# Attention layers and a product-key expert layer over 256 tokens

A Trainium2 kernel in raw Bass, and a series of changes to it. Each change is traced through the code, then its result is given.

Each phase opens its own `nc.Block()`, and inside it the engines are ordered only by counting semaphores and drains. `Projections` keeps two buffers of raw weights, splits each chunk into a high part (scalar engine) and a low part, multiplies both with `hT` into `u[b]` on the tensor engine, and applies Gelu. `route_phase` picks 16 experts for each of 8 heads and leaves two index rows and a gate row in `slots`. `spread_phase` takes 64 groups of `Q = 4` tokens: the vector engine builds selection matrices `a1[b]` and `a2[b]`, the tensor engine multiplies them into `gp[b]`, the scalar engine copies the result to `part[b]` and `spread`, and gpsimd multiplies `part[b]` into `early`, while chunks 36 to 51 are projected alongside. `experts_phase` then accumulates the weighted up-projections into `x`.

## The inputs

The reference program's inputs, by name, type and shape:

~~~text
x: float32 [1, 256, 1024]
attn_norm: float32 [1, 1024]
w_in: float32 [1, 1024, 3072]
q_norm_moba: float32 [1, 64]
k_norm_moba: float32 [1, 64]
q_norm_diff: float32 [1, 2, 64]
k_norm_diff: float32 [1, 2, 64]
lambda_q1: float32 [1, 64]
lambda_k1: float32 [1, 64]
lambda_q2: float32 [1, 64]
lambda_k2: float32 [1, 64]
moba_out_gain: float32 [1, 8, 64]
diff_out_gain: float32 [1, 4, 128]
w_out: float32 [1, 1024, 1024]
ffn_norm: float32 [1, 1024]
peer_query: float32 [1, 1024, 2048]
peer_sub_keys: float32 [1, 8, 2, 128, 128]
peer_down: float32 [1, 16384, 1024]
peer_up: float32 [1, 16384, 1024]
norm_gain_2: float32 [2, 1024]
a_w_in_2: float32 [1, 1024, 10240]
a_w_out_2: float32 [1, 1024, 1024]
a_q_gain_2: float32 [1, 3, 64]
a_k_gain_2: float32 [1, 3, 64]
t5_bias_2: float32 [48, 32]
b_w_in_2: float32 [1, 1024, 4096]
b_w_out_2: float32 [1, 1024, 1024]
b_q_gain_2: float32 [1, 64]
b_k_gain_2: float32 [1, 64]
b_rpb_2: float32 [1, 16, 15, 31]
~~~

## The kernel

This version passes the check below. Parts that the changes do not touch are left out, as marked.

~~~python
import math
from contextlib import ExitStack
import numpy as np
import concourse.bass as bass
from concourse import mybir
F32 = mybir.dt.float32
F32R = mybir.dt.float32r
U32 = mybir.dt.uint32
I32 = mybir.dt.int32
ALU = mybir.AluOpType
ACT = mybir.ActivationFunctionType
AX = mybir.AxisListType
P = 128
SEQ = 256
NT = SEQ // P
D = 1024
KD = D // P
HD = 64
EPS = 1e-6
MASKED = -1e30
LOWEST = -3.0e38
LAMBDA_INIT = 0.8 - 0.6 * math.exp(-0.3 * 0)
NKEYS = 128
HEADS_P = 8
TOPK = 16
SLOTS = HEADS_P * TOPK
EARLY = 36
LATE = 16
DILATIONS = ((128, 1), (512, 4), (2048, 16))
N_HEADS = 16
T5_BUCKETS = 32
GRID_W = 64
RPB_C = 31
REL_ROWS = 7
PAD_C = 127
SKEW = 384
ROOT_SEED = float(0x5F3759DF - 0x00400000 - (1 << 30))
def shape_constants():
# ... lines 39 to 58 left out
    def by_token(v):
        return np.ascontiguousarray(v.reshape(NT, P, HD).transpose(1, 0, 2)).astype(f)
    return {
# ... lines 62 to 68 left out
        "c_iota": np.tile(np.arange(P, dtype=f), (P, 1)),
# ... lines 70 to 72 left out
    def by_pair(w, blocks, pairs):
        return w.reshape(KD, P, blocks, pairs, P).transpose(3, 1, 0, 2, 4)
# ... lines 75 to 105 left out
COLUMNS = {"attn": 0, "ffn": KD, "mix_a": 2 * KD, "mix_b": 3 * KD, "q_a": 4 * KD, "k_a": 4 * KD + 3,
           "q_b": 4 * KD + 6, "k_b": 4 * KD + 7, "o_moba": 4 * KD + 8, "o_diff": 4 * KD + 12}
N_COLUMNS = 4 * KD + 16
N_ROWS = 4 * P + 4 * HD
def wait(eng, sem, value):
    if isinstance(value, int) and value <= 0:
        return
    eng.wait_ge(sem, value)
# ... lines 114 to 141 left out
def norm_phase(nc, name, x, gain, hT, ident, ahead=None):
    with ExitStack() as c:
        def sb(n, s, dt=F32):
            return c.enter_context(nc.sbuf_tensor(f"{name}_{n}", s, dt))
        def sem(n):
            return c.enter_context(nc.semaphore(f"{name}_{n}"))
# ... lines 148 to 151 left out
        pt = c.enter_context(nc.psum_tensor(f"{name}_pt", [P, 4, 4, P], F32))
# ... lines 153 to 157 left out
            def _(sp):
                ahead(sp)
        @block.scalar
        def _(act):
            act.activation(sq[:, 1, :], x[:, 1, :], ACT.Square, accum_out=ssum[:, 1:2]).then_inc(sum_ready, 1)
            act.wait_ge(root_ready, 1)
            act.activation(h[:, 1, :], x[:, 1, :], ACT.Copy, scale=r[:, 1:2]).then_inc(h_ready, 1)
            for n in range(2 * NT):
                t, b = n // 2, n % 2
                act.wait_ge(full_ready, n + 1)
                w = (slice(None), slice(4 * b, 4 * b + 4), slice(t * P, (t + 1) * P))
                act.activation(hT[0][w], full[w], ACT.Copy).then_inc(high_ready, 1)
        @block.tensor
        def _(pe):
            for t in range(NT):
                if t == 1:
                    pe.wait_ge(h_ready, 1)
                for k in range(KD):
                    if t == 0 and k == 0:
                        pe.wait_ge(root_ready, 2)
                    mm = pe.transpose(pt[:, 2 * t + k // 4, k % 4, :], h[:, t, k * P:(k + 1) * P], ident[:])
                    if k % 4 == 3:
                        mm.then_inc(turned, 1)
        @block.vector
        def _(dve):
            dve.tensor_tensor_reduce(sq[:, 0, :], x[:, 0, :], x[:, 0, :], 1.0, 0.0, ALU.mult, ALU.add, ssum[:, 0:1])
            dve.drain()
            dve.wait_ge(sum_ready, 1)
            inverse_root(dve, r[:], ssum[:], D, hm[:], a[:], b_[:])
            dve.tensor_copy(a[:], r[:]).then_inc(root_ready, 1)
            dve.tensor_scalar(h[:, 0, :], x[:, 0, :], r[:, 0:1], None, ALU.mult).then_inc(root_ready, 1)
            for n in range(2 * NT + 1):
                if n < 2 * NT:
                    t, b = n // 2, n % 2
                    dve.wait_ge(turned, n + 1)
                    dve.tensor_tensor(full[:, 4 * b:4 * b + 4, t * P:(t + 1) * P], pt[:, n, :, :],
                                      gain[:, 4 * b:4 * b + 4].unsqueeze(2).broadcast_to([P, 4, P]),
                                      ALU.mult).then_inc(full_ready, 1)
                if n > 0:
                    t, b = (n - 1) // 2, (n - 1) % 2
                    w = (slice(None), slice(4 * b, 4 * b + 4), slice(t * P, (t + 1) * P))
                    dve.wait_ge(high_ready, n)
                    dve.tensor_tensor(hT[1][w], full[w], hT[0][w].bitcast(F32), ALU.subtract)
class Pieces:
    def __init__(self, nc, ctx, name, groups, gated, own_gate, w_dram):
# ... lines 203 to 205 left out
        self.raw = [ctx.enter_context(nc.sbuf_tensor(f"{name}_raw{b}", [P, KD, 3 * P], F32)) for b in range(2)]
        self.landed = [[ctx.enter_context(nc.semaphore(f"{name}_landed{b}_{h}")) for h in range(2)] for b in range(2)]
        if own_gate:
            self.raw_gate = ctx.enter_context(nc.sbuf_tensor(f"{name}_gate", [P, KD, P], F32))
            self.gate_landed = ctx.enter_context(nc.semaphore(f"{name}_gate_landed"))
# ... lines 211 to 213 left out
    def load(self, sp, q, par, j):
        b = self.buffer(par, j)
        n = self.cols[j] // P
        for h in range(2):
            k = slice(KD // 2 * h, KD // 2 * (h + 1))
            sp.dma_start(self.raw[b][:, k, 0:self.cols[j]].rearrange("p k (n c) -> p k n c", n=n),
                         self.w[q][:, k, 3 * j:3 * j + n, :]).then_inc(self.landed[b][h], 16)
    def load_gate(self, sp, q):
        sp.dma_start(self.raw_gate[:], self.w[q][:, :, 3 * self.groups, :]).then_inc(self.gate_landed, 16)
# ... lines 223 to 251 left out
def attention_phase(nc, name, pieces, *, n_pairs, kinds, groups, hT, yT, cons, q_gain=None, k_gain=None,
# ... lines 253 to 268 left out
    KT = groups * NT
    W = 2 * SEQ if "diff" in kinds else groups * SEQ
# ... lines 271 to 278 left out
    def due(p, pb, s, stage):
        for kind in distinct:
            for item, at in enumerate(schedule[kind][2][stage]):
# ... lines 282 to 286 left out
                yield q, (pb - at // SLOTS_STEP) % 2, item
    def in_steps(eng, step):
        lo, hi = last_step + 1, n_pairs - 2
        if distinct == ["bias"] and hi - lo >= 3:
# ... lines 291 to 301 left out
    with ExitStack() as c:
        def sb(n, s, dt=F32):
            return c.enter_context(nc.sbuf_tensor(f"{name}_{n}", s, dt))
        def ps(n, s):
            return c.enter_context(nc.psum_tensor(f"{name}_{n}", s, F32))
        def sem(n):
            return c.enter_context(nc.semaphore(f"{name}_{n}"))
# ... lines 309 to 360 left out
        def _(sp):
# ... lines 362 to 367 left out
            def load_piece(q, qb, j):
                if isinstance(q, int) and q >= n_pairs:
                    return
                wait(sp, lows, (q * ring + j) * 2 - 2)
                pieces.load(sp, q, qb, j)
            def one(q, qb):
# ... lines 374 to 395 left out
        @block.gpsimd
        def _(pool):
            def low(q, qb, j, h):
                w = pieces.buffer(qb, j)
                k = slice(KD // 2 * h, KD // 2 * (h + 1))
                n = slice(0, pieces.cols[j])
                pool.wait_ge(highs, (q * ring + j) * 2 + h + 1)
                pool.tensor_tensor(wl[w][:, k, n], pieces.raw[w][:, k, n], wh[w][:, k, n].bitcast(F32),
                                   ALU.subtract).then_inc(lows, 1)
            def mask(q, j):
                pool.wait_ge(bias_in[j], q * 32 + 32)
                wait(pool, biased, before(q) - (2 if j == 0 else 0))
                pool.tensor_tensor(bias["tile"][j][:].rearrange("p (r c) -> p r c", c=GRID_W),
                                   bias["raw"][j][:].rearrange("p (r c) -> p r c", c=GRID_W),
                                   near[:].unsqueeze(1).broadcast_to([P, SKEW // GRID_W, GRID_W]),
                                   ALU.add).then_inc(bias_ready, 1)
            def step(p, pb):
                for s in range(SLOTS_STEP):
                    for q, qb, n in due(p, pb, s, "split"):
                        low(q, qb, n // 2, n % 2)
                    if own_gate:
                        for q, qb, _ in due(p, pb, s, "split_gate"):
                            pool.wait_ge(gate_high, q + 1)
                            pool.tensor_tensor(gl[:], pieces.raw_gate[:], gh[:].bitcast(F32), ALU.subtract).then_inc(gate_low, 1)
                        for q, qb, j in due(p, pb, s, "mask"):
                            mask(q, j)
            in_steps(pool, step)
        @block.tensor
        def _(pe):
# ... lines 425 to 432 left out
            def product(q, qb, i, part):
# ... lines 434 to 438 left out
                else:
                    b = pieces.buffer(qb, j)
                    pe.wait_ge(lows, (q * ring + j) * 2 + part * 2 // cut + 1)
                    w = (wh[b], wl[b])
                if part == 0:
# ... lines 444 to 474 left out
            def turn(q, u):
                if kind_of(q) == "diff":
                    pe.wait_ge(mixed, before(q) - before(kinds.index("diff")) + u + 1)
                else:
                    pe.wait_ge(probs, before(q) + u + 1)
# ... lines 480 to 522 left out
        def _(act):
            def high(q, qb, j, h):
                w = pieces.buffer(qb, j)
                act.wait_ge(pieces.landed[w][h], pieces.landed_before(q, qb, j) + 16)
                if h == 0:
                    back, jb = 0, j - 2
                    while jb < 0:
                        back, jb = back + 1, jb + ring
                    last = max(i for i in range(nch) if piece_of[i] == jb)
                    wait(act, products, (q - back) * nch + last + 1)
                k = slice(KD // 2 * h, KD // 2 * (h + 1))
                act.activation(wh[w][:, k, 0:pieces.cols[j]], pieces.raw[w][:, k, 0:pieces.cols[j]], ACT.Copy).then_inc(highs, 1)
            def evict(q, qb, i):
                src = pj[pj_of(qb, i)]
                act.wait_ge(products, q * nch + i + 1)
                if chunks[i] == "gate":
                    wait(act, silu_ready, q)
                    act.activation(eg[:], src[:, 0:SEQ], ACT.Exp, scale=-1.0).then_inc(eg_ready, 1)
                    return
                g, t = chunks[i]
                halves = src[:, 0:2 * P].rearrange("p (a c) -> p a c", a=4)
                wait(act, qkn_ready, q * groups + g)
                act.activation(sq[:, t], halves, ACT.Square)
                act.activation(qk[:, t], halves, ACT.Copy).then_inc(squares, 1)
                if i == 0:
                    wait(act, attended, before(q - 1))
                act.activation(vt[qb][:, t, g, :], src[:, 2 * P:3 * P], ACT.Copy).then_inc(evicted, 1)
            def keep_qk(q, qb, g):
                act.wait_ge(qk_turned, q * groups + g + 1)
# ... lines 552 to 554 left out
                if roped:
                    act.activation(tiled(qo), xp[:, :, 0, :], ACT.Copy)
                    act.activation(tiled(ko), xp[:, :, 1, :], ACT.Copy).then_inc(qk_ready, 1)
                else:
                    act.activation(tiled(qo), xp[:, :, 0, ::-1], ACT.Copy, scale=q_gain[:, g:g + 1])
                    act.activation(tiled(ko), xp[:, :, 1, :], ACT.Copy, scale=k_gain[:, g:g + 1]).then_inc(qk_ready, 1)
            def exp(q, qb, u):
                act.wait_ge(biased, before(q) + u + 1)
                if u == 0:
                    wait(act, out_taken, q - 1)
                for m in range(2 if kind_of(q) == "diff" else 1):
                    w = slice(m * SEQ, (m + 1) * SEQ) if roped else slice(0, W)
                    last = act.activation(pr[u % 2][:, w], pr[u % 2][:, w], ACT.Exp, bias=neg[:, u, m:m + 1],
                                          accum_out=tot[qb][:, u, m:m + 1])
                last.then_inc(probs, 1)
            def keep_turned(q, u):
                act.wait_ge(turned, before(q) + u + 1)
                wait(act, attended, before(q) + u - 1)
                act.activation(pts[u % 2][:], pt[:, 0:KT * P], ACT.Copy).then_inc(pts_ready, 1)
            def step(p, pb):
                for s in range(SLOTS_STEP):
# ... lines 576 to 585 left out
                    if own_gate:
                        for q, qb, _ in due(p, pb, s, "split_gate"):
                            act.wait_ge(pieces.gate_landed, q * 16 + 16)
                            wait(act, products, q * nch)
                            act.activation(gh[:], pieces.raw_gate[:], ACT.Copy).then_inc(gate_high, 1)
            in_steps(act, step)
        @block.vector
        def _(dve):
# ... lines 594 to 641 left out
            def output(q, qb):
# ... lines 643 to 652 left out
                else:
                    over = inv[:, :, 0].rearrange("p (j t) -> p t j", j=2).unsqueeze(3).broadcast_to([P, NT, 2, HD])
                    last = dve.tensor_tensor(ona[:].rearrange("p t (j c) -> p t j c", j=2),
                                             ot[:, 0, :].rearrange("p (t j c) -> p t j c", t=NT, j=2), over, ALU.mult)
                    last.then_inc(out_taken, 1)
                dve.drain()
                if not roped:
# ... lines 660 to 671 left out
            def keep_y(q, qb):
# ... lines 673 to 682 left out
                dve.drain()
            def gate(q, qb, i):
                dve.wait_ge(eg_ready, q + 1)
                dve.tensor_scalar(eg[:], eg[:], 1.0, None, ALU.add)
# ... lines 687 to 718 left out
def project_phase(nc, name, yT, wo, landed, x):
    with ExitStack() as c:
        wh = [c.enter_context(nc.sbuf_tensor(f"{name}_wh{b}", [P, D], F32R)) for b in range(2)]
        wl = [c.enter_context(nc.sbuf_tensor(f"{name}_wl{b}", [P, D], F32R)) for b in range(2)]
        acc = c.enter_context(nc.psum_tensor(f"{name}_acc", [P, 4, 512], F32))
        highs, lows, used, done = [c.enter_context(nc.semaphore(f"{name}_{n}")) for n in ("highs", "lows", "used", "done")]
        block = c.enter_context(nc.Block())
        @block.scalar
        def _(act):
            for k in range(KD):
                act.wait_ge(landed[k // 4], 16)
                wait(act, used, k - 1)
                act.activation(wh[k % 2][:], wo[:, k, :], ACT.Copy).then_inc(highs, 1)
        @block.tensor
        def _(pe):
            for k in range(KD):
                pe.wait_ge(lows, k + 1)
                for t in range(NT):
                    for h in range(2):
                        mm = three_passes(pe, acc[:, 2 * t + h, :], [v[:, k, t * P:(t + 1) * P] for v in yT],
                                          [v[k % 2][:, h * 512:(h + 1) * 512] for v in (wh, wl)], k == 0, k == KD - 1)
                        if k == KD - 1:
                            mm.then_inc(done, 1)
                if k < KD - 1:
                    mm.then_inc(used, 1)
        @block.vector
        def _(dve):
            for k in range(KD):
                dve.wait_ge(highs, k + 1)
                dve.tensor_tensor(wl[k % 2][:], wo[:, k, :], wh[k % 2][:].bitcast(F32), ALU.subtract).then_inc(lows, 1)
            for t in range(NT):
                for h in range(2):
                    dve.wait_ge(done, 2 * t + h + 1)
                    dve.tensor_tensor(x[:, t, h * 512:(h + 1) * 512], x[:, t, h * 512:(h + 1) * 512],
                                      acc[:, 2 * t + h, :], ALU.add)
def prepare_phase(nc, d, sbt, scratch, ahead):
    with ExitStack() as c:
        def sb(n, s, dt=F32):
            return c.enter_context(nc.sbuf_tensor(f"prep_{n}", s, dt))
        def sem(n):
            return c.enter_context(nc.semaphore(f"prep_{n}"))
# ... lines 760 to 768 left out
        pst = c.enter_context(nc.psum_tensor("prep_pst", [P, 512], F32))
        psr = c.enter_context(nc.psum_tensor("prep_psr", [P, 512], F32))
# ... lines 771 to 779 left out
        def _(sp):
            sp.dma_start(table[:], d["t5_bias"]).then_inc(table_in, 16)
            sp.dma_start(sbt["ident"][:], d["c_ident"]).then_inc(ident_in, 16)
            sp.dma_start(onehot[:], d["c_onehot"]).then_inc(table_in, 16)
            sp.dma_start(band[:], d["c_band"]).then_inc(table_in, 16)
            for dst, src in loads:
                sp.dma_start(dst, src).then_inc(loaded, 16)
            ahead(sp)
            sp.wait_ge(rows_ready, 1)
            sp.dma_start(scratch["rows"], rows[:]).then_inc(stored, 16)
            sp.wait_ge(stored, 32)
            sp.wait_ge(loaded, 16 * len(loads))
        @block.scalar
        def _(act):
            act.wait_ge(zeroed, 1)
            for h in range(N_HEADS):
                act.dma_start(pad[h * REL_ROWS:(h + 1) * REL_ROWS, 48:48 + RPB_C],
                              d["rpb"][h, 4:4 + REL_ROWS, :]).then_inc(rpb_in, 16)
            act.wait_ge(rpb_in, 16 * N_HEADS)
            act.dma_start(scratch["pad"].rearrange("h r c -> (h r) c"), pad[:]).then_inc(stored, 16)
            act.wait_ge(lsum_ready, 1)
            act.activation(lexp[:], lsum[:], ACT.Exp).then_inc(lexp_ready, 1)
        @block.gpsimd
        def _(pool):
            pool.memset(pad[:], 0.0).then_inc(zeroed, 1)
        @block.tensor
        def _(pe):
            pe.wait_ge(ident_in, 16)
            pe.wait_ge(table_in, 48)
            pe.transpose(pst[0:T5_BUCKETS, 0:3 * N_HEADS], table[:], sbt["ident"][0:48, 0:48]).then_inc(turned, 1)
            pe.wait_ge(tableT_ready, 1)
            pe.matmul(psr[0:3 * N_HEADS, :], tableT[:], onehot[:], start=True, stop=True).then_inc(rows_ps, 1)
        @block.vector
        def _(dve):
            dve.wait_ge(turned, 1)
            dve.tensor_copy(tableT[:], pst[0:T5_BUCKETS, 0:3 * N_HEADS]).then_inc(tableT_ready, 1)
            dve.wait_ge(rows_ps, 1)
            dve.tensor_tensor(rows[:], psr[0:3 * N_HEADS, :], band[:], ALU.add).then_inc(rows_ready, 1)
            dve.wait_ge(loaded, 16 * len(loads))
            g = sbt["rows"]
            lam0 = 4 * P
            for i in range(2):
                o = lam0 + 2 * i * HD
                dve.tensor_tensor_reduce(prod[:, i, :], g[:, o:o + HD], g[:, o + HD:o + 2 * HD], 1.0, 0.0, ALU.mult,
                                         ALU.add, lsum[:, i:i + 1])
            dve.drain()
            dve.tensor_scalar(g[:, 0:P], g[:, 0:P], HD ** -0.5, None, ALU.mult).then_inc(lsum_ready, 1)
            dve.tensor_scalar(g[:, 2 * P:3 * P], g[:, 2 * P:3 * P], HD ** -0.5, None, ALU.mult)
            cols = sbt["columns"]
            for k, n in (("q_a", 3), ("q_b", 1)):
                v = cols[:, COLUMNS[k]:COLUMNS[k] + n]
                dve.tensor_scalar(v, v, HD ** -0.5, None, ALU.mult)
            v = cols[:, COLUMNS["o_diff"]:COLUMNS["o_diff"] + 4]
            dve.tensor_scalar(v, v, 1.0 - LAMBDA_INIT, None, ALU.mult)
            dve.wait_ge(lexp_ready, 1)
            dve.tensor_tensor(ldif[:], lexp[:, 1:2], lexp[:, 0:1], ALU.subtract)
            dve.drain()
            dve.tensor_scalar(sbt["minus_lam"][:], ldif[:], LAMBDA_INIT, None, ALU.subtract)
class Projections:
    def __init__(self, nc, ctx, down, hT):
        self.down, self.hT = down, hT
        self.raw = [ctx.enter_context(nc.sbuf_tensor(f"down_raw{b}", [P, KD, P], F32)) for b in range(2)]
        self.high, self.low = [[ctx.enter_context(nc.sbuf_tensor(f"down_{n}{b}", [P, KD, P], F32R)) for b in range(2)]
                               for n in ("high", "low")]
        self.u = [ctx.enter_context(nc.psum_tensor(f"projection{b}", [P, 512], F32)) for b in range(2)]
        self.landed = [ctx.enter_context(nc.semaphore(f"down_landed{b}")) for b in range(2)]
        self.highs, self.lows, self.projected, self.done = [
            ctx.enter_context(nc.semaphore(n)) for n in ("down_highs", "down_lows", "projected", "gelu_done")]
    def load(self, sp, n, b):
        wait(sp, self.lows, n - 1)
        sp.dma_start(self.raw[b][:], self.down[n]).then_inc(self.landed[b], 16)
    def split_high(self, act, n, b):
        act.wait_ge(self.landed[b], (n - b) * 8 + 16)
        wait(act, self.projected, n - 1)
        act.activation(self.high[b][:], self.raw[b][:], ACT.Copy).then_inc(self.highs, 1)
    def split_low(self, eng, n, b):
        eng.wait_ge(self.highs, n + 1)
        eng.tensor_tensor(self.low[b][:], self.raw[b][:], self.high[b][:].bitcast(F32), ALU.subtract).then_inc(self.lows, 1)
    def project(self, pe, n, b):
        pe.wait_ge(self.lows, n + 1)
        wait(pe, self.done, n - 1)
        for k in range(KD):
            mm = three_passes(pe, self.u[b][:, 0:SEQ], [v[b][:, k, :] for v in (self.high, self.low)],
                              [v[:, k, :] for v in self.hT], k == 0, k == KD - 1)
        mm.then_inc(self.projected, 1)
    def gelu(self, act, n, b, into):
        act.wait_ge(self.projected, n + 1)
        act.activation(into, self.u[b][:, 0:SEQ], ACT.Gelu).then_inc(self.done, 1)
def over_chunks(eng, lo, hi, one):
    if lo == 0:
        one(0, 0)
        one(1, 1)
        lo = 2
    with eng.Fori(lo // 2, hi // 2) as i:
        for b in range(2):
            one(i * 2 + b, b)
def route_phase(nc, weights, hT, sbt, slots, raw, landed, early, proj):
    HP = 2 * HEADS_P
    NW = len(raw)
    with ExitStack() as c:
        def sb(n, s, dt=F32):
            return c.enter_context(nc.sbuf_tensor(f"route_{n}", s, dt))
        def ps(n, s):
            return c.enter_context(nc.psum_tensor(f"route_{n}", s, F32))
        def sem(n):
            return c.enter_context(nc.semaphore(f"route_{n}"))
        wh = [sb(f"wh{b}", [P, KD, P], F32R) for b in range(2)]
        wl = [sb(f"wl{b}", [P, KD, P], F32R) for b in range(2)]
        qh = [sb(f"qh{b}", [P, SEQ]) for b in range(2)]
        score = [sb(f"score{b}", [P, NT, P]) for b in range(2)]
        rest = sb("rest", [P, NT, P])
        best = sb("best", [P, NT, 2, 8])
        besti = sb("besti", [P, NT, 2, 8], U32)
        topv = sb("topv", [P, NT, HP, TOPK])
# ... lines 894 to 915 left out
        def _(sp):
            with sp.Fori(0, HP // NW - 1) as i:
                for b in range(NW):
                    sp.wait_ge(lows, i * NW + b + 1)
                    sp.wait_ge(s_ready, i * NW + b + 1)
                    sp.dma_start(raw[b][:], weights[i * NW + b + NW]).then_inc(landed[b], 16)
            over_chunks(sp, 2, EARLY + 2, lambda n, b: proj.load(sp, n, b))
        def steps(eng, one):
            rounds = HP // NW
            for b in range(NW):
                one(b, b, 0)
            with eng.Fori(1, rounds - 1) as i:
                for b in range(NW):
                    one(i * NW + b, b, i)
            for b in range(NW):
                one((rounds - 1) * NW + b, b, rounds - 1)
        @block.gpsimd
        def _(pool):
            def one(hp, b, i):
                pool.wait_ge(highs, hp + 1)
                pool.tensor_tensor(wl[b % 2][:], raw[b][:, 0:KD, :], wh[b % 2][:].bitcast(F32), ALU.subtract).then_inc(lows, 1)
            steps(pool, one)
            proj.split_low(pool, 0, 0)
            over_chunks(pool, 0, EARLY, lambda n, b: proj.split_low(pool, n + 1, 1 - b))
        @block.tensor
        def _(pe):
            def one(hp, b, i):
                pe.wait_ge(lows, hp + 1)
                wait(pe, q_kept, hp - 1)
                for k in range(KD):
                    mm = three_passes(pe, qp[b % 2][:, 0:SEQ], [v[b % 2][:, k, :] for v in (wh, wl)],
                                      [v[:, k, :] for v in hT], k == 0, k == KD - 1)
                mm.then_inc(q_ready, 1)
                if not isinstance(hp, int) or hp > 0:
                    scores_of(hp - 1, (b - 1) % NW)
            def scores_of(hp, b):
                pe.wait_ge(q_kept, hp + 1)
                wait(pe, s_kept, hp - 1)
                for t in range(NT):
                    mm = pe.matmul(sp_[b % 2][:, t * P:(t + 1) * P], qh[b % 2][:, t * P:(t + 1) * P], raw[b][:, KD, :],
                                   start=True, stop=True)
                mm.then_inc(s_ready, 1)
            steps(pe, one)
            scores_of(HP - 1, NW - 1)
            over_chunks(pe, 0, EARLY, lambda n, b: proj.project(pe, n, b))
            for n, src in enumerate((index[0], index[1], gate)):
                pe.wait_ge(cols_ready, n + 1)
                for t in range(NT):
                    pe.transpose(slots[:, n, t * P:(t + 1) * P], src[:, t, :], sbt["ident"][:])
        @block.scalar
        def _(act):
            def split(hp, b, i):
                act.wait_ge(landed[b], i * 16 + 16)
                wait(act, q_ready, hp - 1)
                act.activation(wh[b % 2][:], raw[b][:, 0:KD, :], ACT.Copy).then_inc(highs, 1)
            def one(hp, b, i):
                if isinstance(hp, int) and hp == 0:
                    split(0, 0, 0)
                if not isinstance(hp, int) or hp + 1 < HP:
                    nb = (b + 1) % NW
                    split(hp + 1, nb, i + (1 if nb == 0 else 0))
                act.wait_ge(q_ready, hp + 1)
                wait(act, s_ready, hp - 1)
                act.activation(qh[b % 2][:], qp[b % 2][:, 0:SEQ], ACT.Copy).then_inc(q_kept, 1)
            steps(act, one)
            def chunk(n, b):
                proj.split_high(act, n + 1, 1 - b)
                proj.gelu(act, n, b, early[:, n, :])
            proj.split_high(act, 0, 0)
            over_chunks(act, 0, EARLY, chunk)
            act.wait_ge(shifted_ready, 1)
            act.activation(gate[:], shifted[:], ACT.Exp).then_inc(gate_exp, 1)
        @block.vector
        def _(dve):
# ... lines 990 to 1026 left out
            for half in range(2):
# ... lines 1028 to 1032 left out
                for t in range(NT):
                    dve.tensor_tensor(match[:], partf[:, t, :].unsqueeze(2).broadcast_to([P, SLOTS, TOPK]),
                                      sbt["iota"][:, 0:TOPK].unsqueeze(1).broadcast_to([P, SLOTS, TOPK]), ALU.is_equal)
                    dve.drain()
                    dve.tensor_tensor(picked[:].rearrange("p (h k) a -> p h k a", h=HEADS_P),
                                      match[:].rearrange("p (h k) a -> p h k a", h=HEADS_P),
                                      topi[:, t, half:HP:2, :].unsqueeze(2).broadcast_to([P, HEADS_P, TOPK, TOPK]), ALU.mult)
                    dve.drain()
                    last = dve.tensor_reduce(index[half][:, t, :], picked[:], AX.X, ALU.add)
                    if t == NT - 1:
                        last.then_inc(cols_ready, 1)
                    dve.drain()
            dve.wait_ge(gate_exp, 1)
            for t in range(NT):
                dve.tensor_reduce(gsum[:, t, :], gate[:, t, :].rearrange("p (h k) -> p h k", k=TOPK), AX.X, ALU.add)
            dve.drain()
            dve.reciprocal(ginv[:], gsum[:])
            dve.drain()
            for t in range(NT):
                v = gate[:, t, :].rearrange("p (h k) -> p h k", k=TOPK)
                last = dve.tensor_tensor(v, v, ginv[:, t, :].unsqueeze(2).broadcast_to([P, HEADS_P, TOPK]), ALU.mult)
            last.then_inc(cols_ready, 1)
def spread_phase(nc, slots, iota, early, spread, late, proj):
    Q = 4
    BODY = 2 * SEQ // Q // late.shape[1]
    with ExitStack() as c:
        def sem(n):
            return c.enter_context(nc.semaphore(f"spread_{n}"))
        def sb(n, s):
            return c.enter_context(nc.sbuf_tensor(f"spread_{n}", s, F32))
        slotT = {k: sb(k, [P, SEQ]) for k in ("i1", "i2", "gate")}
        a1, a2 = [[sb(f"{n}{b}", [P, Q, P]) for b in range(2)] for n in ("a1_", "a2_")]
        part = [sb(f"part{b}", [P, EARLY, Q]) for b in range(2)]
        carrier = sb("carrier", [P, 1])
        gp = [c.enter_context(nc.psum_tensor(f"spread_g{b}", [P, Q, P], F32)) for b in range(2)]
        a1_ready, a2_ready, g_ready, g_kept, merged = [sem(n) for n in ("a1", "a2", "g", "kept", "merged")]
        block = c.enter_context(nc.Block())
        def steps(eng, group, chunk):
            def body(i):
                for b in range(2):
                    if chunk is not None:
                        chunk(i * 2 + b + EARLY if isinstance(i, int) else i * 2 + (b + EARLY), b, i * 2 + b)
                    if group is not None:
                        for g in range(BODY // 2 * b, BODY // 2 * (b + 1)):
                            group(i * BODY + g, g % 2)
            body(0)
            with eng.Fori(1, LATE // 2) as i:
                body(i)
        @block.sync
        def _(sp):
            steps(sp, None, lambda n, b, k: proj.load(sp, n + 2, b))
        @block.vector
        def _(dve):
            def group(n, b):
                wait(dve, g_ready, n - 1)
                for q in range(Q):
                    col = bass.ds(n * Q + q, 1)
                    last = dve.tensor_scalar(a1[b][:, q, :], iota[:], slotT["i1"][:, col], slotT["gate"][:, col],
                                             ALU.is_equal, ALU.mult)
                last.then_inc(a1_ready, 1)
                dve.tensor_tensor(a2[b][:], iota[:].unsqueeze(1).broadcast_to([P, Q, P]),
                                   slotT["i2"][:, bass.ds(n * Q, Q)].unsqueeze(2).broadcast_to([P, Q, P]),
                                   ALU.is_equal).then_inc(a2_ready, 1)
            for n, k in enumerate(slotT):
                dve.tensor_copy(slotT[k][:], slots[:, n, :])
            dve.drain()
            steps(dve, group, None)
            dve.wait_ge(g_kept, SEQ // Q)
            dve.wait_ge(proj.done, EARLY + LATE)
            dve.tensor_tensor(spread[:, 0:LATE, :], spread[:, 0:LATE, :], late[:], ALU.mult)
        @block.tensor
        def _(pe):
            def group(n, b):
                pe.wait_ge(a1_ready, n + 1)
                pe.wait_ge(a2_ready, n + 1)
                wait(pe, g_kept, n - 1)
                for q in range(Q):
                    mm = pe.matmul(gp[b][:, q, :], a2[b][:, q, :], a1[b][:, q, :], start=True, stop=True)
                mm.then_inc(g_ready, 1)
            steps(pe, group, lambda n, b, k: proj.project(pe, n, b))
        @block.scalar
        def _(act):
            def group(n, b):
                act.wait_ge(g_ready, n + 1)
                wait(act, merged, n - 1)
                g = gp[b][:].rearrange("p q i -> p i q")
                act.activation(part[b][:], g[:, 0:EARLY], ACT.Copy)
                act.activation(spread[:, :, bass.ds(n * Q, Q)], g[:, EARLY:], ACT.Copy).then_inc(g_kept, 1)
            def chunk(n, b, k):
                proj.gelu(act, n, b, late[:, k, :])
                proj.split_high(act, n + 1, 1 - b)
            steps(act, group, chunk)
        @block.gpsimd
        def _(pool):
            def group(n, b):
                pool.wait_ge(g_kept, n + 1)
                pool.tensor_tensor(carrier[:], iota[:, 0:1], iota[:, 0:1], ALU.add)
                pool.drain()
                t = bass.ds(n * Q, Q)
                pool.tensor_tensor(early[:, :, t], early[:, :, t], part[b][:], ALU.mult).then_inc(merged, 1)
            steps(pool, group, lambda n, b, k: proj.split_low(pool, n + 1, 1 - b))
def experts_phase(nc, up, early, spread, x, proj):
    READY = EARLY + LATE
    with ExitStack() as c:
        def sb(n, s, dt=F32):
            return c.enter_context(nc.sbuf_tensor(f"experts_{n}", s, dt))
        def sem(n):
            return c.enter_context(nc.semaphore(f"experts_{n}"))
        raw_u = [sb(f"raw_u{b}", [P, D]) for b in range(2)]
        uh, ul = [[sb(f"{n}{b}", [P, D], F32R) for b in range(2)] for n in ("uh", "ul")]
        full = sb("full", [P, SEQ])
        wh, wl = [[sb(f"{n}{b}", [P, SEQ], F32R) for b in range(2)] for n in ("wh", "wl")]
        acc = c.enter_context(nc.psum_tensor("experts_acc", [P, 4, 512], F32))
        up_in = [sem(f"up_in{b}") for b in range(2)]
        u_high, u_low, wgt_ready, added = [sem(n) for n in ("u_high", "u_low", "wgt", "added")]
        block = c.enter_context(nc.Block())
        @block.sync
        def _(sp):
            def load_up(n, b):
                wait(sp, u_low, n - 1)
                sp.dma_start(raw_u[b][:], up[n]).then_inc(up_in[b], 16)
            def load_both(n, b):
                proj.load(sp, n, b)
                load_up(n, b)
            over_chunks(sp, 0, READY + 2, load_up)
            over_chunks(sp, READY + 2, NKEYS, load_both)
        @block.tensor
        def _(pe):
            def add(n, b, stop=False):
                pe.wait_ge(u_low, n + 1)
                pe.wait_ge(wgt_ready, n + 1)
                for t in range(NT):
                    for h in range(2):
                        mm = three_passes(pe, acc[:, 2 * t + h, :], [v[b][:, t * P:(t + 1) * P] for v in (wh, wl)],
                                          [v[b][:, h * 512:(h + 1) * 512] for v in (uh, ul)],
                                          isinstance(n, int) and n == 0, stop)
                mm.then_inc(added, 1)
            def both(n, b):
                proj.project(pe, n + 1, 1 - b)
                add(n, b)
            over_chunks(pe, 0, READY, add)
            proj.project(pe, READY, 0)
            over_chunks(pe, READY, NKEYS - 2, both)
            both(NKEYS - 2, 0)
            add(NKEYS - 1, 1, stop=True)
        @block.scalar
        def _(act):
            def split_up(n, b):
                act.wait_ge(up_in[b], (n - b) * 8 + 16)
                wait(act, added, n - 1)
                act.activation(uh[b][:], raw_u[b][:], ACT.Copy).then_inc(u_high, 1)
            def one(n, b):
                if not isinstance(n, int) or n + 1 < NKEYS:
                    proj.split_high(act, n + 1, 1 - b)
                wait(act, wgt_ready, n)
                proj.gelu(act, n, b, full[:])
                split_up(n, b)
            over_chunks(act, 0, READY, split_up)
            over_chunks(act, READY, NKEYS - 2, one)
            one(NKEYS - 2, 0)
            one(NKEYS - 1, 1)
        @block.vector
        def _(dve):
            def weights(n, b, src):
                wait(dve, added, n - 1)
                dve.tensor_copy(wh[b][:], src)
                dve.drain()
                dve.tensor_tensor(wl[b][:], src, wh[b][:].bitcast(F32), ALU.subtract).then_inc(wgt_ready, 1)
                dve.wait_ge(u_high, n + 1)
                dve.tensor_tensor(ul[b][:], raw_u[b][:], uh[b][:].bitcast(F32), ALU.subtract).then_inc(u_low, 1)
            def one(n, b):
                if not isinstance(n, int) or n + 1 < NKEYS:
                    proj.split_low(dve, n + 1, 1 - b)
                dve.wait_ge(proj.done, n + 1)
                dve.tensor_tensor(full[:], full[:], spread[:, n - EARLY, :], ALU.mult)
                dve.drain()
                weights(n, b, full[:])
            over_chunks(dve, 0, EARLY, lambda n, b: weights(n, b, early[:, n, :]))
            over_chunks(dve, EARLY, READY, lambda n, b: weights(n, b, spread[:, n - EARLY, :]))
            over_chunks(dve, READY, NKEYS - 2, one)
            one(NKEYS - 2, 0)
            one(NKEYS - 1, 1)
            dve.wait_ge(added, NKEYS)
            for t in range(NT):
                for h in range(2):
                    dve.tensor_tensor(x[:, t, h * 512:(h + 1) * 512], x[:, t, h * 512:(h + 1) * 512],
                                      acc[:, 2 * t + h, :], ALU.add)
def clear_semaphores(nc, first):
    with nc.Block() as block:
        @block.gpsimd
        def _(pool):
            pool.sem_clear(range(first, bass.NUM_HW_SEMAPHORES))
def store_phase(nc, x, out):
    with ExitStack() as c:
        stored = c.enter_context(nc.semaphore("stored"))
        block = c.enter_context(nc.Block())
        @block.sync
        def _(sp):
            sp.dma_start(out, x[:]).then_inc(stored, 16)
            sp.wait_ge(stored, 16)
def build(nc, d, out, upto=99, start=0):
    ctx = ExitStack()
    with ctx:
        def sb(n, s, dt=F32, c=ctx):
            return c.enter_context(nc.sbuf_tensor(n, s, dt))
        def sem(n):
            return ctx.enter_context(nc.semaphore(n))
# ... lines 1240 to 1243 left out
        scratch = {"rows": nc.dram_tensor("bias_rows", (3 * N_HEADS, 2 * SEQ), F32).ap(),
                   "pad": nc.dram_tensor("bias_pad", (N_HEADS, REL_ROWS, PAD_C), F32).ap()}
# ... lines 1246 to 1248 left out
        def output_weights(c, name, w):
            wo = c.enter_context(nc.sbuf_tensor(name, [P, KD, D], F32))
            landed = [c.enter_context(nc.semaphore(f"{name}_{h}")) for h in range(2)]
            def load(sp):
                for h in range(2):
                    k = slice(4 * h, 4 * h + 4)
                    sp.dma_start(wo[:, k, :], w[:, k, :]).then_inc(landed[h], 16)
            return wo, landed, load
        with ExitStack() as c:
# ... lines 1258 to 1272 left out
        if start < 2 <= upto:
            with ExitStack() as c:
                slots = c.enter_context(nc.psum_tensor("slots", [P, 4, SEQ], F32))
                proj = Projections(nc, c, d["downT"], hT)
                early = sb("early", [P, EARLY, SEQ], c=c)
                with ExitStack() as c2:
                    raw = [sb(f"route_raw{b}", [P, KD + 1, P], c=c2) for b in range(4)]
                    landed = [sem(f"route_landed{b}") for b in range(4)]
                    def load_route(sp):
                        for b in range(4):
                            sp.dma_start(raw[b][:], d["route"][b]).then_inc(landed[b], 16)
                        for b in range(2):
                            proj.load(sp, b, b)
# ... lines 1286 to 1293 left out
        if start < 3 <= upto:
            with ExitStack() as c:
# ... lines 1296 to 1302 left out
                with ExitStack() as c2:
                    bias = {"tile": [sb(f"bias_a{j}", [P, 3 * SKEW], c=c2) for j in range(2)]}
                    skewed = bass.AP(tensor=scratch["rows"].tensor, offset=0,
                                     ap=[[2 * SEQ, N_HEADS], [1, P], [N_HEADS * 2 * SEQ, 3], [1, SKEW]])
                    def load_a(eng, p, j, sem_):
                        eng.dma_start(bias["tile"][j][:].rearrange("p (g c) -> p g c", g=3), skewed[p * 2 + j]).then_inc(sem_, 16)
                    attention_phase(nc, "mix_a", pieces, n_pairs=8, kinds=["bias"] * 8, groups=3, hT=hT, yT=yT, cons=sbt,
                                    q_gain=column("q_a", 3), k_gain=column("k_a", 3), bias=bias, load_bias=load_a, ahead=load_wo)
                project_phase(nc, "project2", yT, wo, landed, x)
        if start < 4 <= upto:
            with ExitStack() as c:
# ... lines 1314 to 1321 left out
                with ExitStack() as c2:
                    bias = {k: [sb(f"bias_b{k}{j}", [P, SKEW], c=c2) for j in range(2)] for k in ("raw", "tile")}
                    skewed = [bass.AP(tensor=scratch["pad"].tensor, offset=a * PAD_C,
                                      ap=[[REL_ROWS * PAD_C, N_HEADS], [1, GRID_W], [PAD_C, 6], [1, GRID_W]]) for a in range(2)]
                    def load_b(eng, p, j, sem_):
                        for a in range(2):
                            eng.dma_start(bias["raw"][j][a * GRID_W:(a + 1) * GRID_W].rearrange("p (r c) -> p r c", c=GRID_W),
# ... lines 1329 to 1334 left out
def kernel(**inputs):
# ... lines 1336 to 1340 left out
    dram = {name: nc.dram_tensor(f"in_{name}", a.shape, mybir.dt.from_np(a.dtype), kind="ExternalInput").ap()
            for name, a in arrays.items()}
    out = nc.dram_tensor("out_x", (P, NT, D), F32, kind="ExternalOutput").ap()
# ... lines 1344 to 1347 left out
~~~

## The check

Each version is built for the chip and then run in the instruction-level simulator with its race detector on. The run must end, and the outputs must be finite and agree with the reference within bounds. A version can fail by a data race (a PSUM bank conflict among them), a semaphore race, a deadlock, NaN or inf, wrong values, a read of memory that it has not written, or a refusal by the build. The simulator fills memory that was never written with NaN and refuses most reads of bytes that still belong to an earlier tile.

## Change 1, to the kernel above

~~~diff
--- before.py
+++ after.py
@@ -842,28 +842,39 @@
         self.high, self.low = [[ctx.enter_context(nc.sbuf_tensor(f"down_{n}{b}", [P, KD, P], F32R)) for b in range(2)]
                                for n in ("high", "low")]
         self.u = [ctx.enter_context(nc.psum_tensor(f"projection{b}", [P, 512], F32)) for b in range(2)]
-        self.landed = [ctx.enter_context(nc.semaphore(f"down_landed{b}")) for b in range(2)]
+        self.landed = [[ctx.enter_context(nc.semaphore(f"down_landed{b}_{h}")) for h in range(2)] for b in range(2)]
         self.highs, self.lows, self.projected, self.done = [
             ctx.enter_context(nc.semaphore(n)) for n in ("down_highs", "down_lows", "projected", "gelu_done")]
     def load(self, sp, n, b):
-        wait(sp, self.lows, n - 1)
-        sp.dma_start(self.raw[b][:], self.down[n]).then_inc(self.landed[b], 16)
+        for h in range(2):
+            wait(sp, self.lows, n * 2 + (h - 3))
+            sp.dma_start(self.raw[b][:, self.half(h)], self.down[n][:, self.half(h)]).then_inc(self.landed[b][h], 16)
+    def half(self, h):
+        return slice(KD // 2 * h, KD // 2 * (h + 1))
     def split_high(self, act, n, b):
-        act.wait_ge(self.landed[b], (n - b) * 8 + 16)
-        wait(act, self.projected, n - 1)
-        act.activation(self.high[b][:], self.raw[b][:], ACT.Copy).then_inc(self.highs, 1)
+        for h in range(2):
+            act.wait_ge(self.landed[b][h], (n - b) * 8 + 16)
+            wait(act, self.projected, n * 2 + (h - 3))
+            act.activation(self.high[b][:, self.half(h)], self.raw[b][:, self.half(h)], ACT.Copy).then_inc(self.highs, 1)
     def split_low(self, eng, n, b):
-        eng.wait_ge(self.highs, n + 1)
-        eng.tensor_tensor(self.low[b][:], self.raw[b][:], self.high[b][:].bitcast(F32), ALU.subtract).then_inc(self.lows, 1)
-    def project(self, pe, n, b):
-        pe.wait_ge(self.lows, n + 1)
-        wait(pe, self.done, n - 1)
-        for k in range(KD):
+        for h in range(2):
+            k = self.half(h)
+            eng.wait_ge(self.highs, n * 2 + (h + 1))
+            eng.tensor_tensor(self.low[b][:, k], self.raw[b][:, k], self.high[b][:, k].bitcast(F32),
+                              ALU.subtract).then_inc(self.lows, 1)
+    def project_half(self, pe, n, b, h):
+        pe.wait_ge(self.lows, n * 2 + (h + 1))
+        if h == 0:
+            wait(pe, self.done, n - 1)
+        for k in range(KD // 2 * h, KD // 2 * (h + 1)):
             mm = three_passes(pe, self.u[b][:, 0:SEQ], [v[b][:, k, :] for v in (self.high, self.low)],
                               [v[:, k, :] for v in self.hT], k == 0, k == KD - 1)
         mm.then_inc(self.projected, 1)
+    def project(self, pe, n, b):
+        for h in range(2):
+            self.project_half(pe, n, b, h)
     def gelu(self, act, n, b, into):
-        act.wait_ge(self.projected, n + 1)
+        act.wait_ge(self.projected, n * 2 + 2)
         act.activation(into, self.u[b][:, 0:SEQ], ACT.Gelu).then_inc(self.done, 1)
 def over_chunks(eng, lo, hi, one):
     if lo == 0:
@@ -1067,20 +1078,20 @@
         gp = [c.enter_context(nc.psum_tensor(f"spread_g{b}", [P, Q, P], F32)) for b in range(2)]
         a1_ready, a2_ready, g_ready, g_kept, merged = [sem(n) for n in ("a1", "a2", "g", "kept", "merged")]
         block = c.enter_context(nc.Block())
-        def steps(eng, group, chunk):
+        def steps(eng, group, chunk, halves=(0,)):
             def body(i):
                 for b in range(2):
-                    if chunk is not None:
-                        chunk(i * 2 + b + EARLY if isinstance(i, int) else i * 2 + (b + EARLY), b, i * 2 + b)
-                    if group is not None:
-                        for g in range(BODY // 2 * b, BODY // 2 * (b + 1)):
-                            group(i * BODY + g, g % 2)
+                    for g in range(BODY // 2):
+                        if chunk is not None and g in halves:
+                            chunk(i * 2 + (b + EARLY), b, i * 2 + b, halves.index(g))
+                        if group is not None:
+                            group(i * BODY + (BODY // 2 * b + g), g % 2)
             body(0)
             with eng.Fori(1, LATE // 2) as i:
                 body(i)
         @block.sync
         def _(sp):
-            steps(sp, None, lambda n, b, k: proj.load(sp, n + 2, b))
+            steps(sp, None, lambda n, b, k, h: proj.load(sp, n + 2, b))
         @block.vector
         def _(dve):
             def group(n, b):
@@ -1093,7 +1104,7 @@
                 dve.tensor_tensor(a2[b][:], iota[:].unsqueeze(1).broadcast_to([P, Q, P]),
                                    slotT["i2"][:, bass.ds(n * Q, Q)].unsqueeze(2).broadcast_to([P, Q, P]),
                                    ALU.is_equal).then_inc(a2_ready, 1)
-            for n, k in enumerate(slotT):
+            for n, k in enumerate(("i1", "i2", "gate")):
                 dve.tensor_copy(slotT[k][:], slots[:, n, :])
             dve.drain()
             steps(dve, group, None)
@@ -1109,7 +1120,7 @@
                 for q in range(Q):
                     mm = pe.matmul(gp[b][:, q, :], a2[b][:, q, :], a1[b][:, q, :], start=True, stop=True)
                 mm.then_inc(g_ready, 1)
-            steps(pe, group, lambda n, b, k: proj.project(pe, n, b))
+            steps(pe, group, lambda n, b, k, h: proj.project_half(pe, n, b, h), halves=(0, BODY // 4))
         @block.scalar
         def _(act):
             def group(n, b):
@@ -1118,10 +1129,12 @@
                 g = gp[b][:].rearrange("p q i -> p i q")
                 act.activation(part[b][:], g[:, 0:EARLY], ACT.Copy)
                 act.activation(spread[:, :, bass.ds(n * Q, Q)], g[:, EARLY:], ACT.Copy).then_inc(g_kept, 1)
-            def chunk(n, b, k):
-                proj.gelu(act, n, b, late[:, k, :])
-                proj.split_high(act, n + 1, 1 - b)
-            steps(act, group, chunk)
+            def chunk(n, b, k, h):
+                if h == 0:
+                    proj.split_high(act, n + 1, 1 - b)
+                else:
+                    proj.gelu(act, n, b, late[:, k, :])
+            steps(act, group, chunk, halves=(1, BODY // 2 - 1))
         @block.gpsimd
         def _(pool):
             def group(n, b):
@@ -1130,7 +1143,7 @@
                 pool.drain()
                 t = bass.ds(n * Q, Q)
                 pool.tensor_tensor(early[:, :, t], early[:, :, t], part[b][:], ALU.mult).then_inc(merged, 1)
-            steps(pool, group, lambda n, b, k: proj.split_low(pool, n + 1, 1 - b))
+            steps(pool, group, lambda n, b, k, h: proj.split_low(pool, n + 1, 1 - b), halves=(1,))
 def experts_phase(nc, up, early, spread, x, proj):
     READY = EARLY + LATE
     with ExitStack() as c:
~~~

The change splits each `Projections` chunk into two halves that are loaded, split, projected and counted separately, and moves the chunk work in `spread_phase` to chosen groups. Two things are to be checked: whether every threshold on `lows`, `highs` and `projected` names the half whose buffer it guards, and whether the new interleaving of `project_half`, `gelu`, `split_high` and `split_low` leaves no cycle of waits.

A chunk now adds two to `lows`, `highs` and `projected`, so half `h` of chunk `n` is count `2n + h + 1`. `load` refills the half last used by chunk `n - 2`, whose count `2(n - 2) + h + 1` equals `n * 2 + (h - 3)`. `split_high` waits for that count on `projected`, after the tensor engine's last read of the half. `split_low` and `project_half` wait for their own half, `gelu` for both. Every threshold matches. Group matmuls between the halves start in `gp`, a bank apart from `u[b]`; the Trainium skill's PSUM page says a start clears only its own bank's bits.

`BODY // 2` is 4. Per four groups the tensor engine projects before groups 0 and 2; the scalar engine runs `split_high` for `n + 1` before group 1 and `gelu` for `n` before group 3; gpsimd runs `split_low` for `n + 1` before group 1. `split_high` needs chunk `n - 1`, projected one run earlier, and `split_low` needs that `split_high`. Half 0 needs `lows` from the preceding run. `gelu` follows kept group 2, whose matmuls follow half 1. All waits point backwards, so no circle closes.

Verdict: it passes the check.

Result: the version passed the check.

## Change 2, on top of change 1

~~~diff
--- before.py
+++ after.py
@@ -842,18 +842,17 @@
         self.high, self.low = [[ctx.enter_context(nc.sbuf_tensor(f"down_{n}{b}", [P, KD, P], F32R)) for b in range(2)]
                                for n in ("high", "low")]
         self.u = [ctx.enter_context(nc.psum_tensor(f"projection{b}", [P, 512], F32)) for b in range(2)]
-        self.landed = [[ctx.enter_context(nc.semaphore(f"down_landed{b}_{h}")) for h in range(2)] for b in range(2)]
+        self.landed = [ctx.enter_context(nc.semaphore(f"down_landed{b}")) for b in range(2)]
         self.highs, self.lows, self.projected, self.done = [
             ctx.enter_context(nc.semaphore(n)) for n in ("down_highs", "down_lows", "projected", "gelu_done")]
     def load(self, sp, n, b):
-        for h in range(2):
-            wait(sp, self.lows, n * 2 + (h - 3))
-            sp.dma_start(self.raw[b][:, self.half(h)], self.down[n][:, self.half(h)]).then_inc(self.landed[b][h], 16)
+        wait(sp, self.lows, n * 2 - 2)
+        sp.dma_start(self.raw[b][:], self.down[n]).then_inc(self.landed[b], 16)
     def half(self, h):
         return slice(KD // 2 * h, KD // 2 * (h + 1))
     def split_high(self, act, n, b):
+        act.wait_ge(self.landed[b], (n - b) * 8 + 16)
         for h in range(2):
-            act.wait_ge(self.landed[b][h], (n - b) * 8 + 16)
             wait(act, self.projected, n * 2 + (h - 3))
             act.activation(self.high[b][:, self.half(h)], self.raw[b][:, self.half(h)], ACT.Copy).then_inc(self.highs, 1)
     def split_low(self, eng, n, b):
@@ -1071,12 +1070,14 @@
             return c.enter_context(nc.semaphore(f"spread_{n}"))
         def sb(n, s):
             return c.enter_context(nc.sbuf_tensor(f"spread_{n}", s, F32))
-        slotT = {k: sb(k, [P, SEQ]) for k in ("i1", "i2", "gate")}
+        slotT = {k: sb(k, [P, SEQ]) for k in ("i1", "i2", "gate", "minus_gate")}
+        away = sb("away", [P, P])
         a1, a2 = [[sb(f"{n}{b}", [P, Q, P]) for b in range(2)] for n in ("a1_", "a2_")]
         part = [sb(f"part{b}", [P, EARLY, Q]) for b in range(2)]
         carrier = sb("carrier", [P, 1])
         gp = [c.enter_context(nc.psum_tensor(f"spread_g{b}", [P, Q, P], F32)) for b in range(2)]
-        a1_ready, a2_ready, g_ready, g_kept, merged = [sem(n) for n in ("a1", "a2", "g", "kept", "merged")]
+        a1_ready, a2_ready, last_ready, g_ready, g_kept, merged, slots_ready = [
+            sem(n) for n in ("a1", "a2", "last", "g", "kept", "merged", "slots")]
         block = c.enter_context(nc.Block())
         def steps(eng, group, chunk, halves=(0,)):
             def body(i):
@@ -1096,7 +1097,7 @@
         def _(dve):
             def group(n, b):
                 wait(dve, g_ready, n - 1)
-                for q in range(Q):
+                for q in range(Q - 1):
                     col = bass.ds(n * Q + q, 1)
                     last = dve.tensor_scalar(a1[b][:, q, :], iota[:], slotT["i1"][:, col], slotT["gate"][:, col],
                                              ALU.is_equal, ALU.mult)
@@ -1107,6 +1108,7 @@
             for n, k in enumerate(("i1", "i2", "gate")):
                 dve.tensor_copy(slotT[k][:], slots[:, n, :])
             dve.drain()
+            dve.tensor_scalar(slotT["minus_gate"][:], slotT["gate"][:], -1.0, None, ALU.mult).then_inc(slots_ready, 1)
             steps(dve, group, None)
             dve.wait_ge(g_kept, SEQ // Q)
             dve.wait_ge(proj.done, EARLY + LATE)
@@ -1115,6 +1117,7 @@
         def _(pe):
             def group(n, b):
                 pe.wait_ge(a1_ready, n + 1)
+                pe.wait_ge(last_ready, n + 1)
                 pe.wait_ge(a2_ready, n + 1)
                 wait(pe, g_kept, n - 1)
                 for q in range(Q):
@@ -1123,18 +1126,29 @@
             steps(pe, group, lambda n, b, k, h: proj.project_half(pe, n, b, h), halves=(0, BODY // 4))
         @block.scalar
         def _(act):
+            def last_of(n, b):
+                wait(act, g_ready, n - 1)
+                col = bass.ds(n * Q + (Q - 1), 1)
+                act.activation(a1[b][:, Q - 1, :], iota[:], ACT.Abs, bias=slotT["i1"][:, col], scale=-1.0)
+                act.drain()
+                act.activation(a1[b][:, Q - 1, :], a1[b][:, Q - 1, :], ACT.Relu, bias=slotT["gate"][:, col],
+                               scale=slotT["minus_gate"][:, col]).then_inc(last_ready, 1)
             def group(n, b):
+                last_of(n, b)
+                if not isinstance(n, int) or n > 0:
+                    keep(n - 1, 1 - b)
+            def keep(n, b):
                 act.wait_ge(g_ready, n + 1)
                 wait(act, merged, n - 1)
                 g = gp[b][:].rearrange("p q i -> p i q")
                 act.activation(part[b][:], g[:, 0:EARLY], ACT.Copy)
                 act.activation(spread[:, :, bass.ds(n * Q, Q)], g[:, EARLY:], ACT.Copy).then_inc(g_kept, 1)
             def chunk(n, b, k, h):
-                if h == 0:
-                    proj.split_high(act, n + 1, 1 - b)
-                else:
-                    proj.gelu(act, n, b, late[:, k, :])
-            steps(act, group, chunk, halves=(1, BODY // 2 - 1))
+                proj.gelu(act, n, b, late[:, k, :])
+                proj.split_high(act, n + 1, 1 - b)
+            act.wait_ge(slots_ready, 1)
+            steps(act, group, chunk, halves=(BODY // 2 - 1,))
+            keep(SEQ // Q - 1, 1)
         @block.gpsimd
         def _(pool):
             def group(n, b):
@@ -1143,7 +1157,7 @@
                 pool.drain()
                 t = bass.ds(n * Q, Q)
                 pool.tensor_tensor(early[:, :, t], early[:, :, t], part[b][:], ALU.mult).then_inc(merged, 1)
-            steps(pool, group, lambda n, b, k, h: proj.split_low(pool, n + 1, 1 - b), halves=(1,))
+            steps(pool, group, lambda n, b, k, h: proj.split_low(pool, n + 1, 1 - b), halves=(BODY // 2 - 1,))
 def experts_phase(nc, up, early, spread, x, proj):
     READY = EARLY + LATE
     with ExitStack() as c:
~~~

The change restores one load per chunk, moves column `Q - 1` of `a1` to the scalar engine in `last_of`, and delays `keep` by one group. Two things are to be checked: whether the waits among `last_of`, `keep`, the chunk work, tensor engine and gpsimd form no cycle, and whether the `Abs` and `Relu` passes give `gate` at the matching index and zero elsewhere.

`last_of(n)` waits for group `n - 2`'s matmuls. Group `n`'s matmuls wait for `last_ready` at `n + 1` and for `keep(n - 2)`, which the scalar engine issues before `last_of(n)`. `keep(n - 1)` then needs group `n - 1`'s matmuls and group `n - 3`'s merge. Before the fourth group of a run, `gelu` needs the half projected ahead of the third group's matmuls, and `split_high` needs the preceding chunk. gpsimd's `split_low` follows the third merge, hence the third `keep`, which is issued after that `split_high` and needs the third group's matmuls and the first group's merge. The next chunk's first half waits for it. Every edge points backwards, and `keep(SEQ // Q - 1, 1)` supplies the 64th `g_kept`.

`slots_ready` is incremented by the write of `minus_gate`, after the drain behind the three copies. `Abs` gives |i1 - k| at column k; after `act.drain()`, `Relu` takes gate - gate * |i1 - k|. That is `gate` at k = i1. Elsewhere the integer distance is at least 1 and `gate`, an exponential over a sum, is not negative, so the result is zero.

Verdict: it passes the check.

Result: the version passed the check.

## Change 3, on top of change 2

~~~diff
--- before.py
+++ after.py
@@ -1071,7 +1071,6 @@
         def sb(n, s):
             return c.enter_context(nc.sbuf_tensor(f"spread_{n}", s, F32))
         slotT = {k: sb(k, [P, SEQ]) for k in ("i1", "i2", "gate", "minus_gate")}
-        away = sb("away", [P, P])
         a1, a2 = [[sb(f"{n}{b}", [P, Q, P]) for b in range(2)] for n in ("a1_", "a2_")]
         part = [sb(f"part{b}", [P, EARLY, Q]) for b in range(2)]
         carrier = sb("carrier", [P, 1])
@@ -1117,7 +1116,6 @@
         def _(pe):
             def group(n, b):
                 pe.wait_ge(a1_ready, n + 1)
-                pe.wait_ge(last_ready, n + 1)
                 pe.wait_ge(a2_ready, n + 1)
                 wait(pe, g_kept, n - 1)
                 for q in range(Q):
~~~

The change deletes the unused buffer `away` and the tensor engine's wait on `last_ready` before each group's matmuls. Two things are to be checked: whether the remaining waits on `a1_ready`, `a2_ready` and `g_kept` order the matmul's read of `a1[b][:, Q - 1, :]` after the `Relu` in `last_of`, and whether no remaining line refers to `away`.

For each group the vector engine writes columns 0 to 2 of `a1[b]`, and `a1_ready` rides on the third of those writes. `a2_ready` rides on the write of `a2[b]`. Column `Q - 1` is written by the scalar engine: `Abs`, `act.drain()`, then `Relu`, which increments `last_ready`. The tensor engine no longer waits for that semaphore.

Its third wait, `wait(pe, g_kept, n - 1)`, is skipped for groups 0 and 1, and later stands for `keep(n - 2)`, which the scalar engine issues ahead of `last_of(n)`. So no wait covers the `Relu` of the same group. In group 0 the matmul with `q = 3` reads `a1[0][:, 3, :]` once the vector engine's two signals are in, with nothing ordering it after the `Relu` that fills that column. The Trainium skill's overview page states that engines run in parallel and synchronize only through semaphores, so this is a race on a chip too.

`away` appears in the version it starts from only in its allocation; `last_of` uses `a1[b]` and `slotT`. Removing the buffer breaks no reference.

Verdict: it fails with a data race.

Result: the version failed with a data race.

~~~text
RaceCondition: Single-core race (core 0)
READ(spread_a1_0) without proper synchronization with prior op WRITE(spread_a1_0) which is Activation instruction #319, but this READ is only synchronized with Activation instructions through #317.
Prior Instruction I-4374 : ACT Activation out=[dt.float32@spread_a1_0_set+384:[[512, 128], [1, 128]]] in=[dt.float32@spread_a1_0_set+384:[[512, 128], [1, 128]], dt.float32@spread_gate_set+3:[[256, 128], [1, 1]], dt.float32@spread_minus_gate_set+3:[[256, 128], [1, 1]], 0] func=ActivationFunctionType.Relu  update:S[spread_last]++1
[cut]
~~~

## Change 4, on top of change 2

~~~diff
--- before.py
+++ after.py
@@ -1129,9 +1129,9 @@
             def last_of(n, b):
                 wait(act, g_ready, n - 1)
                 col = bass.ds(n * Q + (Q - 1), 1)
-                act.activation(a1[b][:, Q - 1, :], iota[:], ACT.Abs, bias=slotT["i1"][:, col], scale=-1.0)
+                act.activation(away[:], iota[:], ACT.Abs, bias=slotT["i1"][:, col], scale=-1.0)
                 act.drain()
-                act.activation(a1[b][:, Q - 1, :], a1[b][:, Q - 1, :], ACT.Relu, bias=slotT["gate"][:, col],
+                act.activation(a1[b][:, Q - 1, :], away[:], ACT.Relu, bias=slotT["gate"][:, col],
                                scale=slotT["minus_gate"][:, col]).then_inc(last_ready, 1)
             def group(n, b):
                 last_of(n, b)
~~~

The change has `last_of` write its `Abs` result to the single buffer `away`, from which `Relu` fills column `Q - 1` of `a1[b]`. Two things are to be checked: whether each group's `Abs` overwrites `away` only after the preceding group's `Relu` has read it, and whether `Relu` still writes `a1[b]` only after group `n - 2`'s matmuls have finished with it.

`last_of(0, 0)` writes `away` with `Abs`, drains, and reads `away` with `Relu`. No drain follows the `Relu`. Group 0 calls no `keep`, so the scalar engine's next instructions are those of `last_of(1, 1)`, where `wait(act, g_ready, n - 1)` has the value 0 and `wait` returns without emitting anything. The second `Abs` therefore writes `away` with no drain or semaphore after the `Relu` that reads it.

Later groups are no better: `g_ready` at `n - 1`, in `last_of(n)` and in `keep(n - 2)` before it, stands for group `n - 2`, whose `last_ready` covers that group's `Relu` and not group `n - 1`'s. Queue order does not supply the edge either, since the Trainium skill's ScalarE page states that back-to-back ACTIVATEs overlap. The write to `away` races with the preceding read.

The `Relu` write to `a1[b]` comes after the wait for `g_ready` at `n - 1`, which counts group `n - 2`'s four matmuls on the same `b`; the tensor engine reads it only after `last_ready` at `n + 1`. That place holds.

Verdict: it fails with a data race.

Result: the version failed with a data race.

~~~text
RaceCondition: Single-core race (core 0)
WRITE(spread_away) without proper synchronization with prior op READ(spread_away) which is Activation instruction #319, but this WRITE is only synchronized with Activation instructions through #318.
Prior Instruction I-4390 : ACT Activation out=[dt.float32@spread_a1_0_set+384:[[512, 128], [1, 128]]] in=[dt.float32@spread_away_set:[[128, 128], [1, 128]], dt.float32@spread_gate_set+3:[[256, 128], [1, 1]], dt.float32@spread_minus_gate_set+3:[[256, 128], [1, 1]], 0] func=ActivationFunctionType.Relu  update:S[spread_last]++1
Current Instruction I-4391 : ACT Activation out=[dt.float32@spread_away_set:[[128, 128], [1, 128]]] in=[dt.float32@iota_set:[[128, 128], [1, 128]], dt.float32@spread_i1_set+7:[[256, 128], [1, 1]], -1, 0] func=ActivationFunctionType.Abs 
~~~

## Change 5, on top of change 2

~~~diff
--- before.py
+++ after.py
@@ -1071,7 +1071,6 @@
         def sb(n, s):
             return c.enter_context(nc.sbuf_tensor(f"spread_{n}", s, F32))
         slotT = {k: sb(k, [P, SEQ]) for k in ("i1", "i2", "gate", "minus_gate")}
-        away = sb("away", [P, P])
         a1, a2 = [[sb(f"{n}{b}", [P, Q, P]) for b in range(2)] for n in ("a1_", "a2_")]
         part = [sb(f"part{b}", [P, EARLY, Q]) for b in range(2)]
         carrier = sb("carrier", [P, 1])
@@ -1146,9 +1145,7 @@
             def chunk(n, b, k, h):
                 proj.gelu(act, n, b, late[:, k, :])
                 proj.split_high(act, n + 1, 1 - b)
-            act.wait_ge(slots_ready, 1)
             steps(act, group, chunk, halves=(BODY // 2 - 1,))
-            keep(SEQ // Q - 1, 1)
         @block.gpsimd
         def _(pool):
             def group(n, b):
~~~

The change deletes the buffer `away`, the scalar engine's wait on `slots_ready`, and its final `keep` call after `steps`. Two things are to be checked: whether the first `last_of` reads `slotT` only after the vector engine has written `i1`, `gate` and `minus_gate`, and whether `g_kept` still reaches the `SEQ // Q` that the vector engine and gpsimd wait for.

The vector engine fills `slotT` at the start of the phase: three copies from `slots`, a drain, then `minus_gate`, which increments `slots_ready`. The scalar engine's first call is `last_of(0, 0)`, since chunk work comes only before the fourth group. There `wait(act, g_ready, n - 1)` has the value -1 and emits nothing. With the wait on `slots_ready` gone, the first `Abs` has no wait before it and takes `slotT["i1"][:, col]` as its bias while the copy of 256 columns from PSUM has yet to fill it. It reads memory not yet written.

The deleted `keep` is a second fault. `group(n, b)` calls `keep(n - 1, 1 - b)` for n from 1 to 63, giving 63 increments of `g_kept`. gpsimd's group 63 and the vector engine's `dve.wait_ge(g_kept, SEQ // Q)` both need 64, and no other line adds to it. That stall lies at the end of the phase, whereas the unwritten read is the scalar engine's first instruction, so the read is met first.

Deleting `away` is harmless: no line uses it.

Verdict: it reads memory that it has not written, or goes out of bounds.

Result: the version read memory that it had not written, or went out of bounds.

~~~text
RuntimeError: Attempt to read data for sbuf tensor spread_i1 (id: 134) accessed memory that's uninitialized
~~~
